# A change to a kernel

A Trainium2 kernel in Tile. Each change is traced through the code before it is run; then its result is given, and at the end why.

## The inputs

From the reference program:

~~~python
D_MODEL = 1024
BATCH = 1
SEQ = 1024
DEPTH = 1
DEC_BATCH = 1
DEC_SEQ = 256
PAST_LEN = 128
F32 = jnp.float32
N_MIXERS = 4
EXPAND = 2
E_WIDTH = EXPAND * D_MODEL
NORM_EPS = 1e-6
CHUNK = 64
HG_DK = 128
HG_HEADS = E_WIDTH // HG_DK
HG_DV = E_WIDTH // HG_HEADS
HY_EMB = 33
HY_BANDS = (HY_EMB - 1) // 2
HY_FH = 64
HY_INNER = 2
HY_SHORT = 3
HY_FAST_DECAY = 0.3
HY_SLOW_DECAY = 1.5
HY_TARGET = 1e-2
HY_FILTER_SCALE = 0.05
RT_HEADS = 4
RT_QK = D_MODEL
RT_DK = RT_QK // RT_HEADS
RT_DV = E_WIDTH // RT_HEADS
RT_ROPE_BASE = 10000.0
LRU_CONV = 4
LRU_BLOCKS = 16
LRU_BS = E_WIDTH // LRU_BLOCKS
LRU_C = 8.0
N_HG = len(range(0, DEPTH, N_MIXERS))
N_HY = len(range(1, DEPTH, N_MIXERS))
N_RT = len(range(2, DEPTH, N_MIXERS))
N_LRU = len(range(3, DEPTH, N_MIXERS))
kernel_name = 'hybrid_bidir_interleaved_encoder'
~~~

The reference program's inputs, by name, type and shape:

~~~text
x_prompt: float32 [1, 1024, 1024]
x_sample: float32 [1, 256, 1024]
c_prompt: float32 [1, 1024]
c_sample: float32 [1, 1024]
ada_w: float32 [1, 1024, 3072]
ada_b: float32 [1, 3072]
norm_g: float32 [1, 1024]
final_g: float32 [1024]
hg_lb: float32 [2, 2048]
hg_w_in: float32 [1, 1024, 10240]
hg_norm_g: float32 [1, 128]
hg_w_out: float32 [1, 2048, 1024]
hy_w_in: float32 [0, 1024, 8192]
hy_b_in: float32 [0, 8192]
hy_conv_w: float32 [0, 3, 6144]
hy_conv_b: float32 [0, 6144]
hy_f_w1: float32 [0, 33, 64]
hy_f_b1: float32 [0, 64]
hy_f_w2: float32 [0, 2, 64, 64]
hy_f_b2: float32 [0, 2, 64]
hy_f_wout: float32 [0, 64, 4096]
hy_f_freq: float32 [0, 64]
hy_skip: float32 [0, 2048]
hy_w_out: float32 [0, 2048, 1024]
rt_w_in: float32 [0, 1024, 6144]
rt_gn_g: float32 [0, 2048]
rt_w_out: float32 [0, 2048, 1024]
lru_w_in: float32 [0, 1024, 4096]
lru_conv_w: float32 [0, 4, 2048]
lru_conv_b: float32 [0, 2048]
lru_gate_w: float32 [0, 2, 2, 16, 128, 128]
lru_gate_b: float32 [0, 2, 2, 2048]
lru_lambda: float32 [0, 2, 2048]
lru_w_out: float32 [0, 2048, 1024]
~~~

## The kernel

This version passes the check below.

~~~python
import itertools
from contextlib import ExitStack
import concourse.bass as bass
import concourse.tile as tile
from concourse import bass_utils, mybir
from concourse.masks import make_identity
from concourse._compat import with_exitstack
F32 = mybir.dt.float32
F32R = mybir.dt.float32r
U8 = mybir.dt.uint8
U32 = mybir.dt.uint32
AF = mybir.ActivationFunctionType
ALU = mybir.AluOpType
PE = mybir.EngineType.PE
PSUM = bass.MemoryType.PSUM
DRAM = bass.MemoryType.DRAM
P = 128
D = 1024
KT = D // P
E = 2048
NH = 16
TP = 1024
TS = 256
T = TP + TS
NT = T // P
C = 64
EPS = 1e-6
SEGS = ((0, 512), (512, 512), (1024, 256))
HP = 400
LAG = (2.4,2.4)
PACE = (1.15,1.15)
LAG_LAST = 4.0
PACE_LAST = 0.85
PACE_TAIL = 0.9
LEAD = 5
FIRST = (0, 8)
LAST = (7, 9)
@with_exitstack
def kernel_body(
    ctx: ExitStack,
    tc: tile.TileContext,
    x_prompt: bass.AP,
    x_sample: bass.AP,
    c_prompt: bass.AP,
    c_sample: bass.AP,
    ada_w: bass.AP,
    ada_b: bass.AP,
    norm_g: bass.AP,
    final_g: bass.AP,
    hg_lb: bass.AP,
    hg_w_in: bass.AP,
    hg_norm_g: bass.AP,
    hg_w_out: bass.AP,
    y_prompt: bass.AP,
    y_sample: bass.AP,
):
    nc = tc.nc
    pe, act, dve, pool, sp = nc.tensor, nc.scalar, nc.vector, nc.gpsimd, nc.sync
    w_in = hg_w_in[0].rearrange("(k p) n -> p k n", p=P)
    xs = [x_prompt[0, j * P:(j + 1) * P, :] for j in range(TP // P)] + \
         [x_sample[0, j * P:(j + 1) * P, :] for j in range(TS // P)]
    ys = [y_prompt[0, j * P:(j + 1) * P, :] for j in range(TP // P)] + \
         [y_sample[0, j * P:(j + 1) * P, :] for j in range(TS // P)]
    const = ctx.enter_context(tc.tile_pool(name="const", bufs=1))
    dram = ctx.enter_context(tc.tile_pool(name="dram", bufs=1, space=DRAM))
    ps = ctx.enter_context(tc.tile_pool(name="ps", bufs=1, space=PSUM))
    u_dram = dram.tile([P, NH - 1, T], F32, name="u_dram")
    u_last = dram.tile([P, 1, T], F32, name="u_last")
    gate_dram = dram.tile([2, D], F32, name="gate_dram")
    def pj_bank(name):
        return ps.tile([P, 512], F32, tag="pj", bufs=3, name=name)
    def tu_bank(name):
        return ps.tile([P, 512], F32, tag="tu", bufs=2, name=name)
    ident = const.tile([P, P], F32, name="ident")
    make_identity(nc, ident)
    eps_t = const.tile([P, 1], F32, name="eps_t")
    pool.memset(eps_t, EPS)
    ones_r = const.tile([P, P], F32R, name="ones_r")
    dve.memset(ones_r.bitcast(F32), 1.0 / P)
    lbT = const.tile([P, 2 * NH + 1], F32, name="lbT")
    f_scale = const.tile([P, NH], F32, name="f_scale")
    f_bias = const.tile([P, NH], F32, name="f_bias")
    k_bias = const.tile([P, NH], F32, name="k_bias")
    k_scale = const.tile([P, NH], F32, name="k_scale")
    ng_half = const.tile([P, 1], F32, name="ng_half")
    mod = const.tile([P, 2, KT, 2], F32, name="mod")
    csT = const.tile([P, KT, 2], F32, name="csT")
    wp = tc.alloc_tile_pool(name="wp", bufs=1, side="right")
    hpool = tc.alloc_tile_pool(name="hpool", bufs=1, side="right")
    h_hi = [hpool.tile([P, KT, sl], F32R, name=f"h_hi{i}") for i, (_, sl) in enumerate(SEGS)]
    h_lo = [hpool.tile([P, KT, sl], F32R, name=f"h_lo{i}") for i, (_, sl) in enumerate(SEGS)]
    def load_raw(src, name):
        raw = wp.tile([P, 1024], F32, tag="raw", bufs=2, name=f"{name}_r")
        a, b = src.shape[1], src.shape[2]
        sp.dma_start(raw.rearrange("p (a b) -> p a b", a=a), src)
        return raw, name, a
    def split_w(raw, name, a):
        hi = wp.tile([P, 1024], F32R, tag="whi", bufs=3, name=f"{name}_h")
        lo = wp.tile([P, 1024], F32R, tag="wlo", bufs=3, name=f"{name}_l")
        act.copy(hi, raw)
        pool.tensor_tensor(lo, raw, hi.bitcast(F32), ALU.subtract)
        return (hi.rearrange("p (a b) -> p a b", a=a), lo.rearrange("p (a b) -> p a b", a=a))
    order = []
    for e in range(NH):
        if e % 2 == 0:
            order += [("q", e), ("ff", e), ("v", e), ("fb", e), ("z", e)]
        else:
            order += [("ff", e), ("q", e), ("fb", e), ("z", e)]
    col = {"q": 0, "ff": E, "fb": 2 * E, "z": 4 * E}
    ready = {}
    def fetch_raw(i):
        kind, e = order[i]
        if kind == "v":
            return [load_raw(w_in[:, 4 * j:4 * j + 4, 3 * E + e * P:3 * E + (e + 2) * P], f"wv{e}_{j}")
                    for j in range(2)]
        c = col[kind] + e * P
        return load_raw(w_in[:, :, c:c + P], f"w{kind}{e}")
    def split(i, raw):
        ready[i] = [split_w(*r) for r in raw] if order[i][0] == "v" else split_w(*raw)
    def fetch(i):
        if i < len(order):
            split(i, fetch_raw(i))
    p0 = tc.alloc_tile_pool(name="p0", bufs=1)
    ada3 = ada_w[0].rearrange("(k p) n -> p k n", p=P)
    xT = [p0.tile([P, KT, sl], F32, name=f"xT{i}") for i, (_, sl) in enumerate(SEGS)]
    xts, p_acc, aws, raws, mrows = {}, {}, {}, {}, {}
    def load_x(j):
        xts[j] = p0.tile([P, D], F32, tag="xj", bufs=4, name=f"xj{j}")
        sp.dma_start(xts[j], xs[j])
    def load_mod(r, pieces=range(4)):
        for k0, i in [(0, 0), (0, 1), (4, 0), (4, 1)][pieces[0]:pieces[-1] + 1]:
            aws[r, k0, i] = p0.tile([P, 4, 256], F32, tag="aw", bufs=7, name=f"aw{r}_{k0}_{i}")
            sp.dma_start(aws[r, k0, i], ada3[:, k0:k0 + 4, i * D + r * 256:i * D + (r + 1) * 256])
    def norm_x(j):
        xj = xts[j]
        sq = p0.tile([P, D], F32, tag="sq", bufs=1, name=f"sq{j}")
        ssum = p0.tile([P, 1], F32, tag="ssum", bufs=4, name=f"ssum{j}")
        rst = p0.tile([P, 1], F32, tag="rst", bufs=4, name=f"rst{j}")
        act.activation(sq, xj, AF.Square, accum_out=ssum)
        act.activation(rst, ssum, AF.Sqrt, bias=eps_t, scale=1.0 / D)
        dve.reciprocal(rst, rst)
        dve.tensor_scalar_mul(xj, xj, rst)
    def transpose_x(j):
        xj = xts[j]
        si = min(j // 4, 2)
        c = slice(j * P - SEGS[si][0], (j + 1) * P - SEGS[si][0])
        for h in range(2):
            xp = ps.tile([P, 512], F32, tag=("tu", "sc")[h], bufs=2, name=f"xp{j}_{h}")
            for i in range(4):
                k = 4 * h + i
                pe.transpose(xp[:, i * P:(i + 1) * P], xj[:, k * P:(k + 1) * P], ident)
            (act.copy if h else dve.tensor_copy)(
                xT[si][:, 4 * h:4 * h + 4, c], xp.rearrange("p (i c) -> p i c", i=4))
    def make_h(si, r):
        grp = 0 if SEGS[si][0] < TP else 1
        hv = [xT[si][:, k, :] for k in (2 * r, 2 * r + 1)]
        hi = [h_hi[si][:, k, :] for k in (2 * r, 2 * r + 1)]
        lo = [h_lo[si][:, k, :] for k in (2 * r, 2 * r + 1)]
        shift, scale = [[mod[:, s, k, grp:grp + 1] for k in (2 * r, 2 * r + 1)] for s in range(2)]
        act.activation(hv[0], hv[0], AF.Identity, bias=shift[0], scale=scale[0])
        dve.tensor_scalar(hv[1], hv[1], scale[1], shift[1], ALU.mult, ALU.add)
        dve.tensor_copy(hi[0], hv[0])
        act.copy(hi[1], hv[1])
        pool.tensor_tensor(lo[0], hv[0], hi[0].bitcast(F32), ALU.subtract)
        dve.tensor_tensor(lo[1], hv[1], hi[1].bitcast(F32), ALU.subtract)
    def mod_mm(r):
        acc = mod_ps[:, (r % 2) * 256:(r % 2) * 256 + P]
        for k in range(KT):
            for j in range(4):
                pe.matmul(acc[32 * j:32 * j + 2], csT[:, k, :],
                          aws[r, k // 4 * 4, j // 2][:, k % 4, (j % 2) * P:(j % 2 + 1) * P],
                          start=k == 0, stop=k == KT - 1)
        mrows[r] = p0.tile([P, P], F32, tag="mrow", bufs=2, name=f"mrow{r}")
        dve.tensor_copy(mrows[r], acc)
    def mod_tr(r):
        tr = mod_ps[:, (r % 2) * 256 + P:(r % 2 + 1) * 256]
        pe.transpose(tr, mrows[r], ident)
        i2 = slice(2 * r, 2 * r + 2)
        dst = mod[:, :, i2, :]
        dve.tensor_tensor(dst, tr.rearrange("p (s i r) -> p s i r", s=2, r=32)[:, :, :, 0:2],
                          abT[:, :2, i2].broadcast_to([P, 2, 2, 2]), ALU.add)
        dve.scalar_tensor_tensor(dst[:, 1], dst[:, 1], 1.0, abT[:, 2, i2].broadcast_to([P, 2, 2]),
                                 ALU.add, ALU.mult)
    def first_project(r, accs):
        for i, si in accs:
            hi, lo = ready[i]
            for k in (2 * r, 2 * r + 1):
                for n, (a, h) in enumerate(((hi, h_hi), (hi, h_lo), (lo, h_hi))):
                    pe.matmul(p_acc[i, si], a[:, k, :], h[si][:, k, :],
                              start=k == n == 0, stop=k == KT - 1 and n == 2)
    with tc.manual_schedule():
        crow = p0.tile([2 * KT, P], F32, name="crow")
        sp.dma_start(crow[:KT], c_prompt.rearrange("o (k p) -> (o k) p", p=P))
        sp.dma_start(crow[KT:], c_sample.rearrange("o (k p) -> (o k) p", p=P))
        lbrow = p0.tile([2 * NH + 1, P], F32, name="lbrow")
        sp.dma_start(lbrow[:2 * NH], hg_lb.rearrange("l (h p) -> (l h) p", p=P))
        sp.dma_start(lbrow[2 * NH:], hg_norm_g)
        abn = p0.tile([24, P], F32, name="abn")
        sp.dma_start(abn[:16], ada_b[0, :2 * D].rearrange("(a p) -> a p", p=P))
        sp.dma_start(abn[16:], norm_g.rearrange("o (a p) -> (o a) p", p=P))
        for j in range(4):
            load_x(j)
        raws[0] = fetch_raw(0)
        lb_ps = tu_bank("lb_ps")
        pe.transpose(lb_ps[:, 96:112], crow, ident[:16, :16])
        act.activation(csT, lb_ps[:, 96:112].rearrange("p (c k) -> p k c", c=2), AF.Silu)
        pe.transpose(lb_ps[:, :2 * NH + 1], lbrow, ident[:2 * NH + 1, :2 * NH + 1])
        pe.transpose(lb_ps[:, 64:88], abn, ident[:24, :24])
        dve.tensor_copy(lbT, lb_ps[:, :2 * NH + 1])
        abT = p0.tile([P, 3, KT, 1], F32, name="abT")
        dve.tensor_copy(abT, lb_ps[:, 64:88].rearrange("p (s i o) -> p s i o", s=3, o=1))
        mod_ps = ps.tile([P, 512], F32, tag="ob", bufs=1, name="mod_ps")
        dve.memset(mod_ps, 0.0)
        def row(j):
            if j + 2 < 8:
                norm_x(j + 2)
            transpose_x(j)
            if j + 4 < NT:
                load_x(j + 4)
        norm_x(0)
        norm_x(1)
        for j in range(8):
            row(j)
            if j == 2:
                split(0, raws[0])
            if j == 3:
                load_mod(0)
                raws[1] = fetch_raw(1)
            if j == 5:
                load_mod(1, (0, 1, 2))
            if j == 6:
                split(1, raws[1])
        mod_mm(0)
        load_mod(1, (3,))
        mod_tr(0)
        make_h(0, 0)
        make_h(1, 0)
        for i in range(2):
            p_acc[i, 0] = pj_bank(f"pf{i}_0")
        norm_x(8)
        norm_x(9)
        first_project(0, ((0, 0), (1, 0)))
        row(8)
        row(9)
        for i in range(2):
            p_acc[i, 1] = ps.tile([P, 512], F32, tag="sc", bufs=2, name=f"pf{i}_1")
        make_h(2, 0)
        for i in range(2):
            p_acc[i, 2] = tu_bank(f"pf{i}_2")[:, :256]
        for r in range(1, 4):
            mod_mm(r)
            if r < 3:
                load_mod(r + 1)
            first_project(r - 1, ((0, 1),))
            mod_tr(r)
            if r == 3:
                raws[2] = fetch_raw(2)
                wv = [split_w(*raws[2][0])]
            for si in range(3):
                make_h(si, r)
            first_project(r - 1, ((1, 1), (0, 2), (1, 2)))
            if r < 3:
                first_project(r, ((0, 0), (1, 0)))
        first_project(3, ((0, 0), (0, 1), (0, 2), (1, 0)))
        ready[2] = wv + [split_w(*raws[2][1])]
        first_project(3, ((1, 1), (1, 2)))
        e0 = p0.tile([P, NH], F32, name="e0")
        e1 = p0.tile([P, NH], F32, name="e1")
        mx = p0.tile([P, NH], F32, name="mx")
        dve.tensor_tensor(mx, lbT[:, :NH], lbT[:, NH:2 * NH], ALU.max)
        dve.tensor_tensor(e0, lbT[:, :NH], mx, ALU.subtract)
        dve.tensor_tensor(e1, lbT[:, NH:2 * NH], mx, ALU.subtract)
        act.activation(e0, e0, AF.Exp)
        act.activation(e1, e1, AF.Exp)
        dve.tensor_tensor(e1, e1, e0, ALU.add)
        dve.reciprocal(e1, e1)
        dve.tensor_tensor(e0, e0, e1, ALU.mult)
        dve.tensor_scalar(f_scale, e0, -0.5, 0.5, ALU.mult, ALU.add)
        dve.tensor_tensor(f_bias, e0, f_scale, ALU.add)
        dve.tensor_scalar_mul(k_bias, f_scale, 0.5)
        dve.tensor_scalar_mul(k_scale, f_scale, -0.5)
        dve.tensor_scalar_mul(ng_half, lbT[:, 2 * NH:2 * NH + 1], 0.5)
    def gate_rows():
        aws, acc = {}, []
        def load(k):
            aws[k] = wp.tile([P, 1024], F32, tag="raw", bufs=2, name=f"awg{k}")
            sp.dma_start(aws[k], ada_w[0, k * P:(k + 1) * P, 2 * D:])
        def step(k):
            if k == 0:
                acc.append(pj_bank("gacc"))
            for j in range(4):
                pe.matmul(acc[0][32 * j:32 * j + 2, :256], csT[:, k, :], aws[k][:, j * 256:(j + 1) * 256],
                          start=k == 0, stop=k == KT - 1)
            if k < KT - 1:
                load(k + 1)
                return
            grow = pp.tile([P, 512], F32, tag="kt", bufs=2, name="grow")
            gb_ = grow[:, 256:]
            dve.memset(gb_, 0.0)
            for j in range(4):
                for c in range(2):
                    sp.dma_start(gb_[32 * j + c:32 * j + c + 1],
                                 ada_b[:, 2 * D + j * 256:2 * D + (j + 1) * 256])
            for j in range(4):
                r = slice(32 * j, 32 * j + 2)
                dve.tensor_tensor(grow[r, :256], gb_[r], acc[0][r, :256], ALU.add)
                sp.dma_start(gate_dram[:, j * 256:(j + 1) * 256], grow[32 * j:32 * j + 2, :256])
        load(0)
        return [lambda k=k: step(k) for k in range(KT)]
    p0.release()
    pp = tc.alloc_tile_pool(name="pp", bufs=1, reuse_waits="tile")
    reset = pp.tile([P, 512], U8, name="reset")
    pool.memset(reset, 1)
    pool.memset(reset.rearrange("p (n c) -> p n c", c=C)[:, :, 0:1], 0)
    m_fw = pp.tile([P, P], F32, name="m_fw")
    m_bw = pp.tile([P, P], F32, name="m_bw")
    pool.memset(m_fw, 1.0)
    pool.memset(m_bw, 1.0)
    pool.affine_select(m_fw, m_fw, pattern=[[1, P]], compare_op=ALU.is_ge, fill=0.0,
                       base=0, channel_multiplier=-1)
    pool.affine_select(m_bw, m_bw, pattern=[[-1, P]], compare_op=ALU.is_ge, fill=0.0,
                       base=0, channel_multiplier=1)
    a_bw = pp.tile([P, 4, P], F32, name="a_bw")
    pool.memset(a_bw, 0.0)
    def t4(tag, bufs, name, si, dt=F32):
        w = SEGS[si][1]
        return pp.tile([P, w], dt, tag=f"{tag}_{w}", bufs=bufs[0] if w == 512 else bufs[1], name=name)
    def chunks(t):
        return t.rearrange("p (n c) -> p n c", c=C)
    def halves(t):
        return t.rearrange("p (n a c) -> p n a c", a=2, c=C)
    v_t, g_t, k_t, q_t, z_t = {}, {}, {}, {}, {}
    f_t, dec_t, a_t, s_t = {}, {}, {}, {}
    def evac_gate(d):
        def f(e, si, acc):
            g = t4("g", (6, 3), f"g{e}_{d}_{si}", si)
            ins = act.activation(g, acc, AF.Tanh, scale=0.5)
            k = t4("k", (3, 2), f"k{e}_{d}_{si}", si)
            pool.tensor_scalar(k, g, k_scale[:, e:e + 1], k_bias[:, e:e + 1], ALU.mult, ALU.add)
            g_t[e, d, si], k_t[e, d, si] = g, k
            return ins
        return f
    def evac_silu(tag, dst):
        def f(e, si, acc):
            t = t4(tag, (3, 1) if tag == "q" else (3, 1), f"{tag}{e}_{si}", si)
            ins = act.activation(t, acc, AF.Tanh, scale=0.5)
            dve.scalar_tensor_tensor(t, t, 1.0, acc, ALU.add, ALU.mult)
            dst[e, si] = t
            return ins
        return f
    evac = {"q": evac_silu("q", q_t), "z": evac_silu("z", z_t), "ff": evac_gate(0), "fb": evac_gate(1)}
    seg_order = {"q": (0, 1, 2), "z": (1, 0, 2), "ff": (0, 1, 2), "fb": (1, 0, 2)}
    def project(kind, e, w, segs):
        hi, lo = w
        for si in segs:
            s0, sl = SEGS[si]
            acc = pj_bank(f"p{kind}{e}_{si}")
            n = 0
            for k in range(KT):
                for a, h in ((hi, h_hi), (hi, h_lo), (lo, h_hi)):
                    pe.matmul(acc[:, :sl], a[:, k, :], h[si][:, k, :],
                              start=n == 0, stop=n == 3 * KT - 1)
                    n += 1
                if k == KT - 1:
                    with tc.high_priority(offset=HP):
                        last = evac[kind](e, si, acc[:, :sl])
                yield 0.65 * sl / 512
            if kind == "q" and (e, 0, si) in f_t:
                queries(e, 0, si)
        if kind in ("ff", "fb") and (len(segs) == 3 or segs == (2,)):
            with tc.issue_after(last.ins):
                gates(e, 0 if kind == "ff" else 1)
    def project_v(e, w):
        for t in range(NT):
            acc = pj_bank(f"pv{e}_{t}")
            si = min(t // 4, 2)
            c = slice(t * P - SEGS[si][0], (t + 1) * P - SEGS[si][0])
            n = 0
            for k in range(KT):
                hi, lo = w[k // 4]
                for h, a in ((h_hi, hi), (h_hi, lo), (h_lo, hi)):
                    pe.matmul(acc[:, :2 * P], h[si][:, k, c], a[:, k % 4, :],
                              start=n == 0, stop=n == 3 * KT - 1)
                    n += 1
                if k == KT - 1:
                    with tc.high_priority(offset=HP):
                        v = pp.tile([P, 2 * P], F32, tag="v", bufs=10, name=f"vt{e}_{t}")
                        dve.tensor_copy(v, acc[:, :2 * P])
                        v_t[e, t] = v[:, :P]
                        v_t[e + 1, t] = v[:, P:]
                yield 0.33
    def gates(e, d):
        for si in seg_order["ff" if d == 0 else "fb"]:
            g = g_t[e, d, si]
            act.activation(g, g, AF.Ln, bias=f_bias[:, e:e + 1], scale=f_scale[:, e:e + 1])
        mid, last = (32, 63) if d == 0 else (31, 0)
        ca, cb = (0, 1) if d == 0 else (1, 0)
        for si in seg_order["ff" if d == 0 else "fb"]:
            s0, sl = SEGS[si]
            nb, nch = sl // P, sl // C
            g, k = g_t[e, d, si], k_t.pop((e, d, si))
            gs = g if d == 0 else g[:, ::-1]
            dve.tensor_tensor_scan(gs, reset[:, :sl], gs, 0.0, ALU.mult, ALU.add)
            qe = t4("qe", (2, 1), f"qe{e}_{d}_{si}", si)
            ke = t4("ke", (2, 1), f"ke{e}_{d}_{si}", si)
            ku = t4("ku", (2, 1), f"ku{e}_{d}_{si}", si)
            xx = t4("xx", (2, 1), f"xx{e}_{d}_{si}", si)
            g3 = chunks(g)
            dve.tensor_tensor(chunks(qe), g3, g3[:, :, mid:mid + 1].broadcast_to([P, nch, C]), ALU.subtract)
            dve.tensor_tensor(chunks(ku), g3[:, :, last:last + 1].broadcast_to([P, nch, C]), g3, ALU.subtract)
            act.activation(ke, qe, AF.Exp, scale=-1.0)
            act.activation(qe, qe, AF.Exp)
            act.activation(ku, ku, AF.Exp)
            act.activation(g, g, AF.Exp)
            g4, k4, u4, x4 = (halves(t) for t in (g, k, ku, xx))
            dec = pp.tile([P, nb, 2, 1], F32, tag="dec", bufs=4, name=f"dec{e}_{d}_{si}")
            dve.tensor_copy(dec, g4[:, :, :, last:last + 1])
            ds_ = pp.tile([P, nb], F32, tag="decs", bufs=8, name=f"decs{e}_{d}_{si}")
            dve.tensor_tensor(ds_, dec[:, :, 0, 0], dec[:, :, 1, 0], ALU.mult)
            dec_t[e, d, si] = ds_
            dve.tensor_tensor(x4[:, :, ca], u4[:, :, ca], k4[:, :, ca], ALU.mult)
            pool.tensor_tensor(u4[:, :, ca], x4[:, :, ca], dec[:, :, cb].broadcast_to([P, nb, C]), ALU.mult)
            dve.tensor_tensor(u4[:, :, cb], u4[:, :, cb], k4[:, :, cb], ALU.mult)
            (pool if e == NH - 1 and d == 1 else dve).tensor_tensor(ke, ke, k, ALU.mult)
            f_t[e, d, si] = (qe, ke, ku, x4, dec)
            if (e, si) in q_t:
                queries(e, d, si)
    def queries(e, d, si):
        nb = SEGS[si][1] // P
        ca, cb = (0, 1) if d == 0 else (1, 0)
        qe, _, _, x4, dec = f_t[e, d, si]
        q, g4 = q_t[e, si], halves(g_t[e, d, si])
        q4 = halves(q)
        dve.tensor_tensor(x4[:, :, cb], g4[:, :, cb], q4[:, :, cb], ALU.mult)
        pool.tensor_tensor(g4[:, :, cb], x4[:, :, cb], dec[:, :, ca].broadcast_to([P, nb, C]), ALU.mult)
        dve.tensor_tensor(g4[:, :, ca], g4[:, :, ca], q4[:, :, ca], ALU.mult)
        dve.tensor_tensor(qe, qe, q, ALU.mult)
    def attention(e):
        kts, sc_bank = {}, {}
        def used(d, si):
            b0 = SEGS[si][0] // P
            return [(b, b - b0) for b in range(b0, b0 + SEGS[si][1] // P) if b not in (LAST, FIRST)[d]]
        def keys(d, si):
            ku = f_t[e, d, si][2]
            bl = used(d, si)
            tp = tu_bank(f"kt{e}_{d}_{si}")
            for b, i in bl:
                c = slice(i * P, (i + 1) * P)
                pe.transpose(tp[:, c], ku[:, c], ident)
            kt = pp.tile([P, 512], F32, tag="kt", bufs=2, name=f"kts{e}_{d}_{si}")
            c = slice(bl[0][1] * P, (bl[-1][1] + 1) * P)
            dve.tensor_copy(kt[:, c], tp[:, c])
            kts[d, si] = kt
        def states(d, si):
            kt = kts[d, si]
            bl = used(d, si)
            up = tu_bank(f"up{e}_{d}_{si}")
            for b, i in bl if d == 0 else bl[::-1]:
                c = slice(i * P, (i + 1) * P)
                pe.matmul(up[:, c], kt[:, c], v_t[e, b], start=True, stop=True)
            for b, i in bl if d == 0 else bl[::-1]:
                c = slice(i * P, (i + 1) * P)
                s = pp.tile([P, P], F32, tag=f"s{d}", bufs=8, name=f"s{e}_{d}_{b}")
                if b in (FIRST, LAST)[d]:
                    dve.tensor_copy(s, up[:, c])
                else:
                    dve.scalar_tensor_tensor(s, s_t[d, b], dec_t[e, d, si][:, i:i + 1], up[:, c],
                                             ALU.mult, ALU.add)
                s_t[d, b + (1, -1)[d]] = s
        def scores(d, si):
            qe, ke, _, x4, _ = f_t[e, d, si]
            nb = SEGS[si][1] // P
            ca, cb = (0, 1) if d == 0 else (1, 0)
            sps = next(sc_ring)
            for i in range(nb):
                for c in (cb, ca):
                    o = i * P + c * C
                    pe.matmul(sps[c * C:(c + 1) * C, i, c * C:(c + 1) * C],
                              ke[:, o:o + C], qe[:, o:o + C], start=True, stop=True)
                pe.matmul(sps[ca * C:(ca + 1) * C, i, cb * C:(cb + 1) * C],
                          x4[:, i, ca], x4[:, i, cb], start=True, stop=True)
            sc_bank[0] = sps
            mshape = [P, nb, P]
            if d == 0:
                dve.memset(sps[32:64, :nb, 0:32], 0.0)
                dve.memset(sps[96:128, :nb, 64:96], 0.0)
                a_t[si] = t4("aa", (2, 1), f"aa{e}_{si}", si)
                pool.memset(a_t[si], 0.0)
                dve.copy_predicated(a_t[si].rearrange("p (n c) -> p n c", c=P),
                                    m_fw.bitcast(U32).unsqueeze(1).broadcast_to(mshape), sps[:, :nb])
            else:
                dve.memset(sps[0:32, :nb, 32:64], 0.0)
                dve.memset(sps[64:96, :nb, 96:128], 0.0)
                dve.copy_predicated(a_bw[:, :nb], m_bw.bitcast(U32).unsqueeze(1).broadcast_to(mshape),
                                    sps[:, :nb])
                pool.tensor_tensor(a_t[si].rearrange("p (n c) -> p n c", c=P),
                                   a_t[si].rearrange("p (n c) -> p n c", c=P), a_bw[:, :nb], ALU.add)
        obs, mss, left = {}, {}, {}
        def out(b):
            si = min(b // 4, 2)
            s0, sl = SEGS[si]
            i = b - s0 // P
            if si not in obs:
                if si == 2:
                    obs[si] = sc_bank[0][:, 2:].rearrange("p n c -> p (n c)")
                else:
                    obs[si] = ps.tile([P, 512], F32, tag="ob", bufs=1, name=f"ob{e}_{si}")
                left[si] = sl // P
            ob = obs[si]
            c = slice(i * P, (i + 1) * P)
            ops = [(v_t[e, b], a_t[si][:, c])]
            if b not in FIRST:
                ops.append((s_t[0, b], g_t[e, 0, si][:, c]))
            if b not in LAST:
                ops.append((s_t[1, b], g_t[e, 1, si][:, c]))
            for n, (l, r) in enumerate(ops):
                pe.matmul(ob[:, c], l, r, start=n == 0, stop=n == len(ops) - 1)
            left[si] -= 1
            if left[si] == 0:
                tail = e == NH - 1 and si == 2
                rs = pp.tile([P, 512], F32, tag="kt" if tail else "rs", bufs=2 if tail else 1,
                             name=f"rs{e}_{si}")[:, :sl]
                sh = pp.tile([P, 512], F32R, tag="sh", bufs=1, name=f"sh{e}_{si}")[:, :sl]
                sl_ = pp.tile([P, 512], F32R, tag="sl", bufs=1, name=f"sl{e}_{si}")[:, :sl]
                u = z_t.pop((e, si))
                act.activation(rs, ob[:, :sl], AF.Square)
                dve.tensor_copy(sh, rs)
                dve.tensor_tensor(sl_, rs, sh.bitcast(F32), ALU.subtract)
                dve.scalar_tensor_tensor(u, ob[:, :sl], ng_half, u, ALU.mult, ALU.mult)
                mss[si] = (sh, sl_, u, rs)
        def norm(si):
            s0, sl = SEGS[si]
            sh, slo, u, rs = mss[si]
            ms = tu_bank(f"ms{e}_{si}")
            pe.matmul(ms[:, :sl], ones_r, sh, start=True, stop=False)
            pe.matmul(ms[:, :sl], ones_r, slo, start=False, stop=True)
            act.activation(rs, ms[:, :sl], AF.Ln, bias=eps_t)
            act.activation(rs, rs, AF.Exp, scale=-0.5)
            pool.tensor_tensor(u, u, rs, ALU.mult)
            dst = u_dram[:, e, s0:s0 + sl] if e < NH - 1 else u_last[:, 0, s0:s0 + sl]
            sp.dma_start(dst, u)
        return [lambda f=f, a=a: f(*a) for f, a in (
            (keys, (0, 0)), (scores, (0, 0)), (keys, (0, 1)), (scores, (0, 1)), (states, (0, 0)),
            (keys, (0, 2)), (scores, (0, 2)), (states, (0, 1)), (states, (0, 2)),
            (keys, (1, 1)), (scores, (1, 1)), (keys, (1, 0)), (states, (1, 1)), (scores, (1, 0)),
            (out, (4,)), (out, (5,)), (out, (6,)), (out, (7,)), (keys, (1, 2)), (states, (1, 0)),
            (scores, (1, 2)), (out, (0,)), (norm, (1,)), (out, (1,)), (out, (2,)), (out, (3,)),
            (states, (1, 2)), (out, (9,)), (norm, (0,)), (out, (8,)))], lambda: norm(2)
    def pace_of(e):
        return PACE_LAST if e == NH - 1 else PACE[e % 2]
    def piece(todo):
        with tc.high_priority(offset=HP):
            todo.pop(0)()
    HALF = NH // 2
    wo_h, wo_l, ub, y_acc = {}, {}, {}, {}
    def load_wo(pl, e):
        wo_h[e] = pl.tile([P, D], F32R, name=f"wo_h{e}")
        wo_l[e] = pl.tile([P, D], F32R, name=f"wo_l{e}")
        raw = pa.tile([P, D], F32, tag="wraw", bufs=3, name=f"wo{e}_r")
        sp.dma_start(raw, hg_w_out[0, e * P:(e + 1) * P, :])
        act.copy(wo_h[e], raw)
        (pool if e % 2 == 0 and e < HALF or e % 4 == 3 and e >= HALF else dve).tensor_tensor(wo_l[e], raw, wo_h[e].bitcast(F32), ALU.subtract)
    def load_u(j, half):
        pl, bufs = (pb, 2) if half else (pa, 3)
        ur = pa.tile([P, HALF, P], F32, tag="ur", bufs=3, name=f"ur{j}_{half}")
        uh = pl.tile([P, HALF, P], F32R, tag="uh", bufs=bufs, name=f"uh{j}_{half}")
        ul = pl.tile([P, HALF, P], F32R, tag="ul", bufs=bufs, name=f"ul{j}_{half}")
        c = slice(j * P, (j + 1) * P)
        if half:
            sp.dma_start(ur[:, :HALF - 1], u_dram[:, HALF:, c])
            sp.dma_start(ur[:, HALF - 1:], u_last[:, :, c])
        else:
            sp.dma_start(ur, u_dram[:, :HALF, c])
        act.copy(uh, ur)
        dve.tensor_tensor(ul, ur, uh.bitcast(F32), ALU.subtract)
        ub[j, half] = (uh, ul)
    y_tags = ("pj", "pj", "pj", "sc", "sc", "ob", "tu", "tu")
    y_bufs = {"pj": 3, "tu": 2, "sc": 2, "ob": 1}
    def y_bank(j, n):
        if (j, n) not in y_acc:
            tag = y_tags[(2 * j + n) % 8]
            y_acc[j, n] = ps.tile([P, 512], F32, tag=tag, bufs=y_bufs[tag], name=f"y{j}_{n}")
        return y_acc[j, n]
    def y_mm(j, ns, e):
        uh, ul = ub[j, e // HALF]
        for u, w, first, last in ((uh, wo_h, True, False), (uh, wo_l, False, False), (ul, wo_h, False, True)):
            for n in ns:
                pe.matmul(y_bank(j, n), u[:, e % HALF, :], w[e][:, n * 512:(n + 1) * 512],
                          start=first and e == 0, stop=last and e == NH - 1)
    def y_ahead():
        for e in range(HALF):
            for j, n in ((0, 0), (0, 1), (1, 0)):
                y_mm(j, (n,), e)
                yield 0.65
    with tc.manual_schedule(engines={PE}):
        for i in range(2):
            ready.pop(i)
            for si in (0, 1, 2):
                with tc.high_priority(offset=HP):
                    last = evac[order[i][0]](0, si, p_acc[i, si][:, :SEGS[si][1]])
        gates(0, 0)
        sc_banks = [ps.tile([P, 4, P], F32, tag="sc", bufs=2, name=f"sc{i}") for i in range(2)]
        for t in sc_banks:
            dve.memset(t, 0.0)
        sc_ring = itertools.cycle(sc_banks)
        todo, held, extra = [], None, []
        credit, credit2, owner = 0.0, 0.0, 0
        for i, (kind, e) in enumerate(order):
            if i < 2:
                continue
            w = ready.pop(i)
            if kind == "v":
                gen = project_v(e, w)
            else:
                gen = project(kind, e, w, seg_order[kind])
            fetch(i + 1)
            if (kind, e) == ("ff", 1):
                extra = gate_rows()
            pace = pace_of(owner)
            for dt in gen:
                credit += dt
                credit2 += dt
                if todo and credit >= pace:
                    piece(todo)
                    credit -= pace
                if extra and credit2 >= 4.0:
                    extra.pop(0)()
                    credit2 = 0.0
            if kind == "fb":
                while todo:
                    piece(todo)
                todo, late = attention(e)
                if held:
                    todo.insert(3, held)
                held = late
                owner = e
                credit = pace_of(e) - (LAG_LAST if e == NH - 1 else LAG[e % 2])
        hpool.release()
        wp.release()
        pa = tc.alloc_tile_pool(name="pa", bufs=1, side="right", reuse_waits="tile")
        with tc.high_priority(offset=1500):
            load_u(0, 0)
            load_wo(pa, 0)
        load_wo(pa, 1)
        load_u(1, 0)
        for e in range(2, HALF):
            load_wo(pa, e)
        load_u(2, 0)
        todo.append(held)
        for _ in range(LEAD):
            piece(todo)
        credit = 0.0
        for dt in y_ahead():
            credit += dt
            if len(todo) > 1 and credit >= PACE_TAIL:
                piece(todo)
                credit -= PACE_TAIL
        while len(todo) > 1:
            piece(todo)
        for e in range(HALF):
            y_mm(1, (1,), e)
        piece(todo)
        pp.release()
        pb = tc.alloc_tile_pool(name="pb", bufs=1, reuse_waits="tile")
        for e in range(HALF, NH):
            load_wo(pb, e)
        load_u(0, 1)
        load_u(1, 1)
        fg = pb.tile([P, D], F32, name="fg")
        sp.dma_start(fg, final_g.partition_broadcast(P))
        gb = pb.tile([P, D], F32, name="gb")
        for e in range(HALF):
            y_mm(2, (0, 1), e)
        load_u(3, 0)
        for e in range(HALF):
            y_mm(3, (0, 1), e)
        for j in range(NT):
            if j in FIRST:
                sp.dma_start(gb, gate_dram[FIRST.index(j), :].partition_broadcast(P))
            xj = pa.tile([P, D], F32, tag="wraw", bufs=3, name=f"xj2_{j}")
            sp.dma_start(xj, xs[j])
            if 0 < j and j + 3 < NT:
                load_u(j + 3, 0)
            if j == 0:
                for e in range(HALF, NH):
                    y_mm(0, (0, 1), e)
                    y_mm(1, (0, 1), e)
            elif j == NT - 1:
                for n in range(2):
                    for e in range(NH):
                        y_mm(j, (n,), e)
            elif j > 1:
                for e in range(HALF if j < 4 else 0, NH):
                    y_mm(j, (0, 1), e)
            if j + 2 < NT:
                load_u(j + 2, 1)
            yt = pb.tile([P, D], F32, tag="yt", bufs=1, name=f"yt{j}")
            ssum = pb.tile([P, 2], F32, tag="ssum2", bufs=2, name=f"ssum2_{j}")
            for n in range(2):
                c = slice(n * 512, (n + 1) * 512)
                dve.tensor_tensor(yt[:, c], y_bank(j, n), gb[:, c], ALU.mult)
                dve.tensor_tensor(yt[:, c], yt[:, c], xj[:, c], ALU.add)
                act.activation(y_bank(j, n), yt[:, c], AF.Square, accum_out=ssum[:, n:n + 1])
            rst = pb.tile([P, 1], F32, tag="rst2", bufs=2, name=f"rst2_{j}")
            dve.tensor_tensor(rst, ssum[:, 0:1], ssum[:, 1:2], ALU.add)
            act.activation(rst, rst, AF.Sqrt, bias=eps_t, scale=1.0 / D)
            dve.reciprocal(rst, rst)
            for n in range(2):
                c = slice(n * 512, (n + 1) * 512)
                dve.scalar_tensor_tensor(yt[:, c], yt[:, c], rst, fg[:, c], ALU.mult, ALU.mult)
                sp.dma_start(ys[j][:, c], yt[:, c])
        pb.release()
        pa.release()
_INS = ['x_prompt', 'x_sample', 'c_prompt', 'c_sample', 'ada_w', 'ada_b', 'norm_g', 'final_g',
        'hg_lb', 'hg_w_in', 'hg_norm_g', 'hg_w_out']
_OUTS = [((1, TP, D), 'float32'), ((1, TS, D), 'float32')]
def kernel(**inputs):
    import numpy as _np
    import concourse.bacc as _bacc
    import concourse.tile as _tile
    from concourse import mybir as _mybir
    from concourse.bass_utils import run_bass_kernel_spmd as _run
    nc = _bacc.Bacc("TRN2", target_bir_lowering=False, num_devices=1)
    arrays, args = {}, []
    for name in _INS:
        a = _np.ascontiguousarray(inputs[name])
        arrays[f"in_{name}_dram"] = a
        args.append(nc.dram_tensor(f"in_{name}_dram", a.shape, _mybir.dt.from_np(a.dtype), kind="ExternalInput").ap())
    for i, (shape, dtype) in enumerate(_OUTS):
        dt = _mybir.dt.from_np(_np.dtype(dtype))
        args.append(nc.dram_tensor(f"out_{i}_dram", shape, dt, kind="ExternalOutput").ap())
    with _tile.TileContext(nc) as tc:
        kernel_body(tc, *args)
    r = _run(nc, [arrays], core_ids=[0])
    return tuple(r.results[0][f"out_{i}_dram"] for i in range(len(_OUTS)))
~~~

## The check

Each version is built for the chip and then run in the instruction-level simulator with its race detector on. The run must end, and the outputs must be finite and agree with the reference within bounds. A version can fail by a data race, a semaphore race, a deadlock, NaN or inf, wrong values, a read of memory that it has not written, or a refusal by the build. The simulator fills memory that was never written with NaN and refuses most reads of bytes that still belong to an earlier tile. Tile gives a tile its slot at its first write; tiles of one tag take their slots in the order in which the code first writes them, while other ready work may be reordered; a deadlock over slots is found when the kernel is built.

## Change 1, to the kernel above

~~~diff
--- before.py
+++ after.py
@@ -28,11 +28,11 @@
 SEGS = ((0, 512), (512, 512), (1024, 256))
 HP = 400
 LAG = (2.4,2.4)
-PACE = (1.15,1.15)
+PACE = (1.5, 1.5)
 LAG_LAST = 4.0
-PACE_LAST = 0.85
-PACE_TAIL = 0.9
-LEAD = 5
+PACE_LAST = 1.1
+PACE_TAIL = 1.15
+LEAD = 4
 FIRST = (0, 8)
 LAST = (7, 9)
 @with_exitstack
@@ -467,35 +467,45 @@
                     dve.scalar_tensor_tensor(s, s_t[d, b], dec_t[e, d, si][:, i:i + 1], up[:, c],
                                              ALU.mult, ALU.add)
                 s_t[d, b + (1, -1)[d]] = s
-        def scores(d, si):
-            qe, ke, _, x4, _ = f_t[e, d, si]
+        def scores(si):
             nb = SEGS[si][1] // P
-            ca, cb = (0, 1) if d == 0 else (1, 0)
-            sps = next(sc_ring)
+            sps = [next(sc_ring), next(sc_ring)]
+            f = [f_t[e, d, si] for d in (0, 1)]
+            def diag(d, i, c):
+                qe, ke = f[d][0], f[d][1]
+                o = i * P + c * C
+                pe.matmul(sps[d][c * C:(c + 1) * C, i, c * C:(c + 1) * C],
+                          ke[:, o:o + C], qe[:, o:o + C], start=True, stop=True)
+            def cross(d, i):
+                x4 = f[d][3]
+                ca, cb = (0, 1) if d == 0 else (1, 0)
+                pe.matmul(sps[d][ca * C:(ca + 1) * C, i, cb * C:(cb + 1) * C],
+                          x4[:, i, ca], x4[:, i, cb], start=True, stop=True)
             for i in range(nb):
-                for c in (cb, ca):
-                    o = i * P + c * C
-                    pe.matmul(sps[c * C:(c + 1) * C, i, c * C:(c + 1) * C],
-                              ke[:, o:o + C], qe[:, o:o + C], start=True, stop=True)
-                pe.matmul(sps[ca * C:(ca + 1) * C, i, cb * C:(cb + 1) * C],
-                          x4[:, i, ca], x4[:, i, cb], start=True, stop=True)
-            sc_bank[0] = sps
+                diag(0, i, 0)
+                diag(0, i, 1)
+                diag(1, i, 0)
+                diag(1, i, 1)
+                cross(0, i)
+                cross(1, i)
+            sc_bank[0] = sps[1]
             mshape = [P, nb, P]
-            if d == 0:
-                dve.memset(sps[32:64, :nb, 0:32], 0.0)
-                dve.memset(sps[96:128, :nb, 64:96], 0.0)
-                a_t[si] = t4("aa", (2, 1), f"aa{e}_{si}", si)
-                pool.memset(a_t[si], 0.0)
-                dve.copy_predicated(a_t[si].rearrange("p (n c) -> p n c", c=P),
-                                    m_fw.bitcast(U32).unsqueeze(1).broadcast_to(mshape), sps[:, :nb])
-            else:
-                dve.memset(sps[0:32, :nb, 32:64], 0.0)
-                dve.memset(sps[64:96, :nb, 96:128], 0.0)
-                dve.copy_predicated(a_bw[:, :nb], m_bw.bitcast(U32).unsqueeze(1).broadcast_to(mshape),
-                                    sps[:, :nb])
-                pool.tensor_tensor(a_t[si].rearrange("p (n c) -> p n c", c=P),
-                                   a_t[si].rearrange("p (n c) -> p n c", c=P), a_bw[:, :nb], ALU.add)
+            dve.memset(sps[0][32:64, :nb, 0:32], 0.0)
+            dve.memset(sps[0][96:128, :nb, 64:96], 0.0)
+            a_t[si] = t4("aa", (2, 1), f"aa{e}_{si}", si)
+            pool.memset(a_t[si], 0.0)
+            dve.copy_predicated(a_t[si].rearrange("p (n c) -> p n c", c=P),
+                                m_fw.bitcast(U32).unsqueeze(1).broadcast_to(mshape), sps[0][:, :nb])
+            dve.memset(sps[1][0:32, :nb, 32:64], 0.0)
+            dve.memset(sps[1][64:96, :nb, 96:128], 0.0)
+            dve.copy_predicated(a_bw[:, :nb], m_bw.bitcast(U32).unsqueeze(1).broadcast_to(mshape),
+                                sps[1][:, :nb])
+            pool.tensor_tensor(a_t[si].rearrange("p (n c) -> p n c", c=P),
+                               a_t[si].rearrange("p (n c) -> p n c", c=P), a_bw[:, :nb], ALU.add)
         obs, mss, left = {}, {}, {}
+        def outs(*bs):
+            for b in bs:
+                out(b)
         def out(b):
             si = min(b // 4, 2)
             s0, sl = SEGS[si]
@@ -540,12 +550,11 @@
             dst = u_dram[:, e, s0:s0 + sl] if e < NH - 1 else u_last[:, 0, s0:s0 + sl]
             sp.dma_start(dst, u)
         return [lambda f=f, a=a: f(*a) for f, a in (
-            (keys, (0, 0)), (scores, (0, 0)), (keys, (0, 1)), (scores, (0, 1)), (states, (0, 0)),
-            (keys, (0, 2)), (scores, (0, 2)), (states, (0, 1)), (states, (0, 2)),
-            (keys, (1, 1)), (scores, (1, 1)), (keys, (1, 0)), (states, (1, 1)), (scores, (1, 0)),
-            (out, (4,)), (out, (5,)), (out, (6,)), (out, (7,)), (keys, (1, 2)), (states, (1, 0)),
-            (scores, (1, 2)), (out, (0,)), (norm, (1,)), (out, (1,)), (out, (2,)), (out, (3,)),
-            (states, (1, 2)), (out, (9,)), (norm, (0,)), (out, (8,)))], lambda: norm(2)
+            (keys, (0, 0)), (keys, (0, 1)), (states, (0, 0)), (keys, (0, 2)), (states, (0, 1)),
+            (states, (0, 2)), (keys, (1, 1)), (scores, (1,)), (keys, (1, 0)), (states, (1, 1)),
+            (scores, (0,)), (outs, (4, 5)), (outs, (6, 7)), (keys, (1, 2)), (states, (1, 0)),
+            (scores, (2,)), (outs, (0, 1)), (norm, (1,)), (outs, (2, 3)), (states, (1, 2)),
+            (outs, (9,)), (norm, (0,)), (outs, (8,)))], lambda: norm(2)
     def pace_of(e):
         return PACE_LAST if e == NH - 1 else PACE[e % 2]
     def piece(todo):
~~~

### Trace

1. The diff, hunk by hunk.
   - Constants: `PACE` goes to 1.5, `PACE_LAST` to 1.1, `PACE_TAIL` to 1.15, and `LEAD` from 5 to 4. They affect only where pieces fall among projection matmuls.
   - `scores(d, si)` becomes `scores(si)`. It takes both "sc" banks, reads `f_t[e, 0, si]` and `f_t[e, 1, si]` together, and interleaves the matmuls of both directions. It then does the PSUM memsets, the `aa` tile, `a_bw` and the add.
   - `sc_bank[0] = sps[1]`.
   - `outs(*bs)` wraps `out`.
   - The piece list has 23 entries instead of 30. Every `scores` call stands after `(keys, (1, 1))`, in the segment order 1, 0, 2.

2. Bank ring. Two `next(sc_ring)` calls per `scores` on a cycle of 2 always give bank 0 to d=0 and bank 1 to d=1. The old six calls per head ended with `(1, 2)` on bank 1, and `sc_bank[0] = sps[1]` is also bank 1. For segment 2, nb=2, so scores use columns 0..255 and `sc_bank[0][:, 2:]` uses 256..511. That placement is unchanged.

3. Do unwritten parts of a score bank matter?
   - For d=1, ca=1 and cb=0. The matmuls write both diagonal 64x64 blocks and rows 64..127 by columns 0..63. Rows 0..63 by columns 64..127 stay stale.
   - `m_bw` keeps only p >= c, so that block is masked.
   - For d=0 the stale block is rows 64..127 by columns 0..63, and `m_fw` keeps c >= p.
   - Both banks were filled by `dve.memset(t, 0.0)` before the loop, so no byte is unwritten. This closes.

4. Accumulation flags. Every score matmul has `start=True, stop=True`. The Trainium skill's PSUM page says a first matmul clears bits and not data, and no score block is added to later. Clearing a neighbour's bits in the same bank harms nothing. All contractions start at partition 0 with K=128, so there are no different row tiles. The new interleaving of `diag` and `cross` over two banks is legal.

5. Names and operands. `f[d][0]`, `[1]` and `[3]` are qe, ke and x4, matching `f_t[e, d, si] = (qe, ke, ku, x4, dec)`. `attention(e)` is called after the "fb" generator has ended, so `gates(e, 1)` has already filled `f_t[e, 1, si]`. `queries` for both directions has been emitted as well. No key is missing.

6. Can both directions' tiles be live at once? The allocations are in `gates`:
   - `qe = t4("qe", (2, 1), ...)`, and the same `(2, 1)` for ke, ku and xx.
   - `t4` uses the tag `f"{tag}_{w}"` and `bufs[0] if w == 512 else bufs[1]`. The direction is in the name but not in the tag.
   - So `qe_512` has 2 slots and `qe_256` has 1, shared by d=0 and d=1.

7. The old order on these slots, head 0.
   - `gates(0, 0)` first-writes qe for si 0, 1, 2. Both `qe_512` slots and the `qe_256` slot are then taken.
   - `gates(0, 1)` wants slots for si 1, 0, 2. Its first writes are `dve.tensor_tensor(chunks(qe), ...)`, which wait for the release of the d=0 tiles.
   - Those tiles' last readers were the old `scores(0, 0)`, `(0, 1)` and `(0, 2)` pieces. They need only d=0 data and stood on PE ahead of every d=1 piece, so each released its slot and the d=1 gates advanced.
   - The code traces `gates(0, 1)` before those readers. That is allowed, because a release depends on all accessors.

8. The new order on the 512 slots, head 0.
   - The PE pieces are keys(0,0), keys(0,1), states(0,0), keys(0,2), states(0,1), states(0,2), keys(1,1), scores(1), and so on.
   - The keys pieces free `ku_512` and `ku_256` tiles of d=0, but none of them reads qe, ke or xx.
   - qe for (d=1, si=1) needs the slot of qe(0,0) or qe(0,1).
   - qe(0,0) is read by `diag(0, i, c)` in `scores(0)`, which is behind `scores(1)` on PE. qe(0,1) is read in `scores(1)` itself, up to i=3.
   - `scores(1)` at i=0 issues `diag(1, 0, 0)`, which reads qe(1,1) before the d=0 reads of i=1, 2, 3.
   - PE runs under `tc.manual_schedule(engines={PE})`, so it keeps the written order.
   - PE reaches even less: `keys(1, 1)` transposes ku(1,1), and ku is computed by `act.activation(ku, ku, AF.Exp)` and multiplied by k. ku has its own slots, freed by keys(0,0), so this piece might get through if the scheduler takes ready work out of order. `diag(1, 0, 0)` cannot.

9. The cycle: first write of qe(1,1) → release of qe(0,0) or qe(0,1) → `scores(0)`, or `diag(0, 3, 1)` of `scores(1)` → `diag(1, 0, 0)` on in-order PE → first write of qe(1,1). Could the DVE's freedom to reorder break it? No, since every edge is a slot, a data dependency or the PE order.

10. The 256 slot gives the same result without any piece order. `scores(2)` needs qe(0,2) and qe(1,2) alive together from one slot. `diag(1, 0, 0)` precedes `diag(0, 1, 0)` in the i loop, so the d=0 tile cannot be released first. `ke_256` behaves alike. `xx_256` does too: `cross(0, 1)`, its last d=0 reader, follows `cross(1, 0)`.

11. Remaining places.
    - `outs(4, 5)` and the others call `out` in the old order.
    - `todo.insert(3, held)` puts norm(2) of the previous head after `states(0, 0)`, and its "tu" bank is still rotated in trace order.
    - With `LEAD = 4`, the trailing `len(todo) > 1` loops still run all pieces before `held`.
    - `kts[1, 2]` and the `s0`/`s1` tiles keep writers before readers. On the 8 slots of tag `s0`, eight d=0 states are now written before any `out`. The old list also wrote all of them before `(out, (4,))`.

12. Weighing. The access checks in steps 2 to 5 are clean. The slot cycle of steps 8 to 10 arises at head 0 on every schedule. A slot that can never be released is found while the kernel is being built, before any data is computed. The forecast is a deadlock over the `qe`/`ke`/`xx` slots, met first at head 0's d=1 gates against `scores(1)`.

Verdict before the run: it deadlocks (chance of passing: 3 in 100).

### Result

The version deadlocked.

~~~text
DeadlockException: Deadlock detected!
Tile aa1_1_2335 (needed by I-2336, InstMemset from kernel.py::496) is waiting for a slot of tag 'aa_512' of pool 'pp' (bufs=2); all of that tag's slots are held by aa0_0_1586, aa0_1_1497.
Tile aa1_2_2531 (needed by I-2532, InstMemset from kernel.py::496) is waiting for a slot of tag 'aa_256' of pool 'pp' (bufs=1); all of that tag's slots are held by aa0_2_1704.
Tile awg2_1604 (needed by I-1605, InstDMACopy from kernel.py::287) is waiting for a slot of tag 'raw' of pool 'wp' (bufs=2); all of that tag's slots are held by awg0_1510, awg1_1521.
Tile qe0_1_1_1262 (needed by I-1266, InstTensorTensor from kernel.py::409) is waiting for a slot of tag 'qe_512' of pool 'pp' (bufs=2); all of that tag's slots are held by qe0_0_0_817, qe0_0_1_840.
Tile qe0_1_2_1308 (needed by I-1312, InstTensorTensor from kernel.py::409) is waiting for a slot of tag 'qe_256' of pool 'pp' (bufs=1); all of that tag's slots are held by qe0_0_2_863.
Tile xx0_1_1_1265 (needed by I-1276, InstTensorTensor from kernel.py::421) is waiting for a slot of tag 'xx_512' of pool 'pp' (bufs=2); all of that tag's slots are held by xx0_0_0_820, xx0_0_1_843.
Tile xx0_1_2_1311 (needed by I-1322, InstTensorTensor from kernel.py::421) is waiting for a slot of tag 'xx_256' of pool 'pp' (bufs=1); all of that tag's slots are held by xx0_0_2_866.
If the tiles on a line above must be live at the same time, raise bufs= for their tag or give some of them another tag.
  line 741, in kernel: with _tile.TileContext(nc) as tc:
~~~

## Trying a fix

Steps 8 to 10 found it: `qe0_1_1` and `xx0_1_1` wait behind two 512 slots, `qe0_1_2` and `xx0_1_2` behind one 256 slot. Paired scores need three and two slots; ke's product can live in k, and q, z and s1 can return the space.

~~~diff
--- before.py
+++ after.py
@@ -336,5 +336,5 @@
             g = t4("g", (6, 3), f"g{e}_{d}_{si}", si)
             ins = act.activation(g, acc, AF.Tanh, scale=0.5)
-            k = t4("k", (3, 2), f"k{e}_{d}_{si}", si)
+            k = t4("k", (4, 2), f"k{e}_{d}_{si}", si)
             pool.tensor_scalar(k, g, k_scale[:, e:e + 1], k_bias[:, e:e + 1], ALU.mult, ALU.add)
             g_t[e, d, si], k_t[e, d, si] = g, k
@@ -343,5 +343,5 @@
     def evac_silu(tag, dst):
         def f(e, si, acc):
-            t = t4(tag, (3, 1) if tag == "q" else (3, 1), f"{tag}{e}_{si}", si)
+            t = t4(tag, (2, 1), f"{tag}{e}_{si}", si)
             ins = act.activation(t, acc, AF.Tanh, scale=0.5)
             dve.scalar_tensor_tensor(t, t, 1.0, acc, ALU.add, ALU.mult)
@@ -402,8 +402,8 @@
             gs = g if d == 0 else g[:, ::-1]
             dve.tensor_tensor_scan(gs, reset[:, :sl], gs, 0.0, ALU.mult, ALU.add)
-            qe = t4("qe", (2, 1), f"qe{e}_{d}_{si}", si)
-            ke = t4("ke", (2, 1), f"ke{e}_{d}_{si}", si)
+            qe = t4("qe", (3, 2), f"qe{e}_{d}_{si}", si)
+            ke = t4("ke", (1, 1), f"ke{e}_{d}_{si}", si)
             ku = t4("ku", (2, 1), f"ku{e}_{d}_{si}", si)
-            xx = t4("xx", (2, 1), f"xx{e}_{d}_{si}", si)
+            xx = t4("xx", (3, 2), f"xx{e}_{d}_{si}", si)
             g3 = chunks(g)
             dve.tensor_tensor(chunks(qe), g3, g3[:, :, mid:mid + 1].broadcast_to([P, nch, C]), ALU.subtract)
@@ -422,6 +422,6 @@
             pool.tensor_tensor(u4[:, :, ca], x4[:, :, ca], dec[:, :, cb].broadcast_to([P, nb, C]), ALU.mult)
             dve.tensor_tensor(u4[:, :, cb], u4[:, :, cb], k4[:, :, cb], ALU.mult)
-            (pool if e == NH - 1 and d == 1 else dve).tensor_tensor(ke, ke, k, ALU.mult)
-            f_t[e, d, si] = (qe, ke, ku, x4, dec)
+            (pool if e == NH - 1 and d == 1 else dve).tensor_tensor(k, ke, k, ALU.mult)
+            f_t[e, d, si] = (qe, k, ku, x4, dec)
             if (e, si) in q_t:
                 queries(e, d, si)
@@ -461,5 +461,5 @@
             for b, i in bl if d == 0 else bl[::-1]:
                 c = slice(i * P, (i + 1) * P)
-                s = pp.tile([P, P], F32, tag=f"s{d}", bufs=8, name=f"s{e}_{d}_{b}")
+                s = pp.tile([P, P], F32, tag=f"s{d}", bufs=(8, 4)[d], name=f"s{e}_{d}_{b}")
                 if b in (FIRST, LAST)[d]:
                     dve.tensor_copy(s, up[:, c])
~~~

`scores(1)` finds qe and xx for (0,0), (0,1) and (1,1) live, then frees two 512 slots; segment 2 has both directions. Four k slots hold a head's products. Pool pp gains 8192 bytes per partition in qe, xx and k and returns 8192 in ke, q, z and s1. The risk is a tighter tag: s1 must recycle behind `outs(4, 5)` and `outs(6, 7)`, and q behind `scores(1)`. Both stand early enough on PE, so a pass is likely. Chance of passing: 83 in 100.

The patched version passed the check.

The run confirms that the slot cycle is gone, pool `pp` still fits, and the shorter q, z and s1 rings bring no deadlock, race or wrong value; the patched version was not run on a chip. The patch cures the fault. It keeps the paired scores and gives up double-buffered `ke_512`, the third 512 slot of q and z, and four of the eight slots of tag `s1`. No run tested those hunks alone. The printed code shows no other place to mend.

## Why change 1 failed

Tiles that must be live together need that many slots of their tag. The rule comes from the build's slot allocation and from `t4`, which leaves the direction out of the tag. Before the change the d=0 `scores` pieces stood ahead of every d=1 piece on PE, so each d=0 tile was released before PE needed its successor.

PE, in written order, stops before any d=1 score, at `keys(1, 1)`: it transposes a ku whose `ca` half is rewritten from `x4`, and that xx tile has no slot. The `aa` and `raw` lines are likely consequences further down the PE order.

On a chip. The build stops while the instructions are being ordered, so no program exists and nothing reaches a chip.

The trace in hindsight. The forecast was right, but one part of step 8 is false: it says that `keys(1, 1)` might get through because ku has its own slots. The line `pool.tensor_tensor(u4[:, :, ca], x4[:, :, ca], ...)` makes the finished ku depend on xx, so `keys(1, 1)` is blocked too. Step 12 repeats the slip where it says that the deadlock is met first against `scores(1)`.

Step 6 decided the case, by seeing that the direction is in the tile's name but not in its tag. The cycle that step 9 closed through PE order is real, and so is the one-slot case of step 10. The message does not list ke, whose first write `act.activation(ke, qe, AF.Exp, scale=-1.0)` needs the blocked qe. It lists no ku tile either, which fits step 8's view that the keys pieces free slots for it, but having a slot does not finish that tile.

The trace named no second fault, and the patched version met none.

To carry over. When a change merges two per-direction pieces into one that reads both directions' tiles, count for each shared tag, at each width, how many tiles must be live before the first in-order reader of the second direction, and compare that with `bufs`.
